# A change to a kernel

A Trainium2 kernel in Tile. Each change is traced through the code before it is run; then its result is given, and at the end why.

## The inputs

From the reference program:

~~~python
D_MODEL = 1024
BATCH = 1
SEQ = 256
DEPTH = 1
SSM_GROUP = 16
SSM_STATE = 64
SSM_WIDTH = D_MODEL // 2
SSM_GROUPS = SSM_WIDTH // SSM_GROUP
HEAD_DIM = 64
N_HEADS = D_MODEL // HEAD_DIM
N_KV = N_HEADS // 4
HPG = N_HEADS // N_KV
ATTN_WIDTH = N_HEADS * HEAD_DIM
KV_WIDTH = N_KV * HEAD_DIM
CMP_BLOCK = 32
CMP_STRIDE = 16
CMP_HIDDEN = 4 * HEAD_DIM
SLC_BLOCK = 64
SLC_TOPK = 16
WINDOW = 512
Q_CHUNK = 64
FORCED_SCORE = 1e4
IN_WIDTH = ATTN_WIDTH + 6 * KV_WIDTH + 3 * N_HEADS + SSM_WIDTH + 2 * D_MODEL
N_GROUPS = 4
EXP_PER_GROUP = 8
N_EXPERTS = N_GROUPS * EXP_PER_GROUP
TOPK_IN_GROUP = 2
D_EXPERT = D_MODEL // 4
MOE_BLOCK = 128
EPS = 1e-6
NEG = -1e30
kernel_name = "hybrid_s5_nsa_hmoe_adaln"
~~~

The reference program's inputs, by name, type and shape:

~~~text
x: float32 [1, 256, 1024]
c: float32 [1, 1024]
ada_w: float32 [1, 1024, 6144]
ada_b: float32 [1, 6144]
norm1_g: float32 [1, 1024]
w_in: float32 [1, 1024, 5168]
ssm_lam_re: float32 [1, 32, 64]
ssm_lam_im: float32 [1, 32, 64]
ssm_log_dt: float32 [1, 32]
ssm_b_re: float32 [1, 32, 64, 16]
ssm_b_im: float32 [1, 32, 64, 16]
ssm_c_re: float32 [1, 32, 16, 64]
ssm_c_im: float32 [1, 32, 16, 64]
ssm_d: float32 [1, 32, 16]
ssm_w_glu: float32 [1, 512, 512]
ssm_w_o: float32 [1, 512, 1024]
nsa_cmp_pos: float32 [1, 2, 32, 64]
nsa_cmp_w1: float32 [1, 2, 2048, 256]
nsa_cmp_w2: float32 [1, 2, 256, 64]
nsa_w_o: float32 [1, 1024, 1024]
w_out: float32 [1, 1024, 1024]
norm2_g: float32 [1, 1024]
moe_w_group: float32 [1, 1024, 4]
moe_b_group: float32 [1, 4]
moe_w_expert: float32 [1, 1024, 32]
moe_b_expert: float32 [1, 32]
moe_w_gate: float32 [1, 32, 1024, 256]
moe_w_up: float32 [1, 32, 1024, 256]
moe_w_down: float32 [1, 32, 256, 1024]
final_g: float32 [1024]
~~~

## The kernel

This version passes the check below. Parts that the changes do not touch are left out, as marked.

~~~python
import math
from contextlib import ExitStack, nullcontext
import concourse.bass as bass
import concourse.tile as tile
from concourse import mybir
from concourse.bass import ds
from concourse._compat import with_exitstack
F32 = mybir.dt.float32
F32R = mybir.dt.float32r
BF16 = mybir.dt.bfloat16
AF = mybir.ActivationFunctionType
ALU = mybir.AluOpType
AX = mybir.AxisListType
PSUM = bass.MemoryType.PSUM
# ... lines 15 to 23 left out
NW = 4
QUADS = [(e, 4, 32) for e in range(NW, NE, 4)]
BLOCKS = QUADS[:2] + [(0, 2, 64)] + QUADS[2:3] + [(2, 2, 64)] + QUADS[3:]
# ... lines 27 to 41 left out
WIN = ["ks", "kw", "vs", "vw", "q0", "q1", "q2", "q3",
       "ga0", "gs0", "ga1", "gs1", "ga2", "gs2", "ga3", "gs3"]
@with_exitstack
def hybrid(ctx: ExitStack, tc: tile.TileContext, A, out, dbg=None, stop=None):
    nc = tc.nc
    V, S, G, T = nc.vector, nc.scalar, nc.gpsimd, nc.tensor
# ... lines 48 to 53 left out
    ringA = ctx.enter_context(tc.tile_pool(name="ringA", bufs=NA))
# ... lines 55 to 59 left out
    def room(name, e, shape, pool=None):
# ... lines 61 to 65 left out
        for s_ in shape:
            n *= s_
# ... lines 68 to 72 left out
        def tile(self, shape, dt, name, tag):
            return proj.tile(shape, dt, name=name, tag=self.tag_)
    def load(src, shape, name, pool=None):
        v = room(name, "", shape, pool)
        nc.sync.dma_start(v, src)
        return v
    prs = ctx.enter_context(ExitStack())
    proj = prs.enter_context(tc.tile_pool(name="proj", bufs=1))
# ... lines 81 to 93 left out
    for b in range(2):
        nc.sync.dma_start(x[:, b], A["x"][b])
        if b == 0:
            nc.sync.dma_start(pk[:, 0:NPK0], A["pk"][:, 0:NPK0])
    pkb = pp.tile([128, 1024], F32, name="pkb")
    win = {}
    def load_win(nm):
        if nm not in win:
            win[nm] = load(A["win"][WIN.index(nm)], [8, 256], f"win_{nm}")
    ada1, slab = [], []
    set_rings([Late("whi"), Late("wlo")] + [ringA] * NA)
    for k in range(8):
        ada1.append(load(A["adat"][k], [8, 256], f"ada1_{k}"))
        if k == 1:
            nc.sync.dma_start(pkb, A["pk"][:, NPK1:NPK])
        if k == 6:
            nc.sync.dma_start(pk[:, NPK0:NPK1], A["pk"][:, NPK0:NPK1])
        if k % 2 == 0:
            two = room("slab", k, [2, 1024])
        nc.sync.dma_start(two[:, k % 2], A["w4"][k])
        slab.append(two[:, k % 2])
    rb = cp.tile([1, 36], F32, name="rb")
    nc.sync.dma_start(rb, A["rb"])
# ... lines 117 to 150 left out
    V.tensor_scalar(maskc1, cend, tq, NEG, op0=ALU.is_gt, op1=ALU.mult)
    V.memset(maskc1[:, 15:16], NEG)
    rowv = cp.tile([128, 1], F32, name="rowv")
    V.tensor_scalar(rowv, tq, 31.0, None, op0=ALU.is_ge)
# ... lines 155 to 165 left out
    for b in range(2):
        V.tensor_scalar(tok1[:, b], tq.to_broadcast([128, 2]), 128.0 * b + 1.0, None, op0=ALU.add)
    def rsqrt1(o, last, part, pool, nm):
# ... lines 169 to 171 left out
        V.tensor_scalar(v_, last, part, 1.0 / D, op0=ALU.add, op1=ALU.mult)
        V.tensor_scalar(h_, last, part, -0.5 / D, op0=ALU.add, op1=ALU.mult)
        V.tensor_scalar(o.bitcast(I32), v_.bitcast(I32), -0.5, 1597463007.0, op0=ALU.mult, op1=ALU.add)
        for _ in range(3):
# ... lines 176 to 181 left out
    V.tensor_scalar(ct, ct, 0.5, 0.5, op0=ALU.mult, op1=ALU.add)
    V.tensor_mul(ct, ct, P("c"))
    V.tensor_copy(csb, ct.unsqueeze(2).to_broadcast([128, 8, 32]))
# ... lines 185 to 200 left out
    def mod_sum(slot, vec, k, tag):
        pm_k = bank(f"pm{vec}{k}", tag)
        for j in range(2):
            for t in range(4):
                T.matmul(pm_k[32 * t:32 * t + 32, 0:256], lhsT=csb[:, 2 * t + j], rhs=slot[:, 2 * t + j], start=j == 0, stop=j == 1, tile_position=(0, 32 * t))
# ... lines 206 to 215 left out
    hTh = proj.tile([128, 8, 256], F32R, name="hTh", tag="hTh")
    hTl = proj.tile([128, 8, 256], F32R, name="hTl", tag="hTl")
    whi = proj.tile([128, 2, 1024], F32R, name="whi", tag="whi")
# ... lines 219 to 225 left out
    def split(src, nm, npart=2):
# ... lines 227 to 240 left out
        T.matmul(o, lhsT=ah, rhs=bh, start=start, stop=False)
        T.matmul(o, lhsT=ah, rhs=bl, start=False, stop=False)
        pe_last[0] = T.matmul(o, lhsT=al, rhs=bh, start=False, stop=stop)
    ADA = {"vc": 8, "ks": 9, "kw": 10, "vs": 11, "vw": 12, "ng": 13, "gs1": 14, "gs3": 15,
           "q0": 16, "gs0": 17, "q1": 18, "ga0": 19, "q2": 20, "ga1": 21, "q3": 22, "ga2": 23}
    SUM = {"ga0": 16, "q2": 17, "ga1": 18, "gs2": 19, "ga2": 20, "ga3": 21, "nwo1": 22, "nwo3": 23}
    def tick(nm):
        while mod_due:
            with tc.issue_after(pe_last[0].ins):
                mod_end(*mod_due.pop(0))
        if nm in ADA:
            with tc.issue_after((pool_last if ADA[nm] > 15 else pe_last)[0].ins):
                ada_next(ADA[nm])
        if nm in SUM:
# ... lines 255 to 257 left out
    def proj_T(nm):
# ... lines 259 to 261 left out
        for k in range(8):
            for m in range(2):
                c = slice(128 * m, 128 * m + 128)
                mm3(o[:, m], w[k][0][:, c], w[k][1][:, c], hTh[:, k], hTl[:, k], k + m == 0, k + m == 8)
        tick(nm if nm != "q0" else "")
        return o
    def proj_N(nm):
# ... lines 269 to 271 left out
        for k in range(8):
            for b in range(2):
                sl = slice(128 * b, 128 * b + 128)
# ... lines 275 to 281 left out
    def ada_next(sl):
        if sl < 16:
            p_ = mod_sum(load(A["adat"][sl], [8, 256], f"ada_{sl}"), 2, sl - 8, "s")
            if early[0]:
                mod_due.append(p_)
# ... lines 287 to 290 left out
        for h in range(2):
            w = adt[:, h]
            G.dma_start(w, A["adat"][sl][:, 4 * h:4 * h + 4])
# ... lines 294 to 301 left out
    def ada_sum(sl):
        with tc.issue_after(pe_last[0].ins):
# ... lines 304 to 312 left out
    def rows(p_):
# ... lines 314 to 316 left out
        hfs.append(hf)
# ... lines 318 to 322 left out
    for k in range(8):
        if k < 6:
            pms.append(mod_sum(ada1[k + 2], 0, k + 2, "s"))
# ... lines 326 to 360 left out
        V.tensor_scalar(ebits, n_, 127.0, 8388608.0, op0=ALU.add, op1=ALU.mult)
        V.tensor_scalar(r_, q_, -1.0, 1.0, op0=ALU.mult, op1=ALU.add)
        V.reciprocal(r_, r_)
        V.scalar_tensor_tensor(r_, q_, 1.0, r_, op0=ALU.add, op1=ALU.mult)
# ... lines 365 to 376 left out
    V.tensor_scalar(q_, r_, 0.25, None, op0=ALU.mult)
# ... lines 378 to 383 left out
        V.scalar_tensor_tensor(sn, sn, a_, sh_, op0=ALU.add, op1=ALU.mult)
        V.scalar_tensor_tensor(cs_, cs_, b_, sh_, op0=ALU.add, op1=ALU.mult)
    V.scalar_tensor_tensor(sn, sn, 1.0, q_, op0=ALU.add, op1=ALU.mult)
    V.scalar_tensor_tensor(cs_, cs_, -0.5, sh_, op0=ALU.add, op1=ALU.mult)
    V.tensor_scalar(cs_, cs_, 1.0, None, op0=ALU.add)
    for _ in range(2):
        V.tensor_mul(q_, sn, sn)
        V.scalar_tensor_tensor(sn, sn, 2.0, cs_, op0=ALU.mult, op1=ALU.mult)
# ... lines 392 to 425 left out
    def bc(a):
        return a.unsqueeze(2).to_broadcast([128, 16, 16])
# ... lines 428 to 439 left out
    for hv in range(2):
        ps_, cs = slice(64 * hv, 64 * hv + 64), slice(16 * hv, 16 * hv + 16)
        for r in range(2):
            S.copy(B0[ps_, :, r, cs], cur[r][ps_])
    for j in range(4):
# ... lines 445 to 448 left out
        for hv in range(2):
            ps_ = slice(64 * hv, 64 * hv + 64)
# ... lines 451 to 453 left out
    for gq in range(8):
        pst = bank(f"pst{gq}", "pt").rearrange("p (a b) -> p a b", a=4)
        for i in range(4):
            T.transpose(pst[:, i], bw[:, 2 * gq + i // 2, i % 2], ident)
        S.copy(Wt[:, 2 * gq:2 * gq + 2].rearrange("p a b c -> p (a b) c"), pst)
    pwt = pp.tile([128, 2, 4, 2, 16], F32, name="pwt")
    def times(o, a, b):
        n = b.shape[1]
        p1, p2 = pwt[:, 0, 0:n], pwt[:, 1, 0:n]
        for p_, r in ((p1, 0), (p2, 1)):
            V.tensor_tensor(p_, a[:, r].unsqueeze(1).unsqueeze(2).to_broadcast([128, n, 2, 16]), b, op=ALU.mult)
# ... lines 465 to 467 left out
    later.enter_context(tc.issue_after(rows_last[0].ins))
# ... lines 469 to 481 left out
    for i_ in range(3):
# ... lines 483 to 485 left out
        V.tensor_copy(aS[:, i_, 0], sq[:, 0:1].to_broadcast([128, 2, 16]))
# ... lines 487 to 503 left out
    for j in range(5):
# ... lines 505 to 508 left out
        for hv in range(2):
            ps_ = slice(64 * hv, 64 * hv + 64)
# ... lines 511 to 514 left out
    G.tensor_mul(skip, ident[0:32, 0:32].unsqueeze(1).to_broadcast([32, 16, 32]), P("dskip")[0:32].unsqueeze(2).to_broadcast([32, 16, 32]))
    G.memset(Tt, 0.0)
    pst = bank("pst2", "pt").rearrange("p (a b) -> p a b", a=4)
    for gi in range(4):
        for r in range(3):
            for q in range(4):
                gp = 4 * gi + q
                if r < 2:
                    T.matmul(pst[32 * q:32 * q + 32, gi], lhsT=B0[:, gp, r], rhs=Vc[:, gp, r, 0:128], start=r == 0, stop=False, tile_position=(0, 32 * q))
                else:
                    T.matmul(pst[32 * q:32 * q + 32, gi, 0:32], lhsT=ident[0:32, 0:32], rhs=skip[:, gp], start=False, stop=True, tile_position=(0, 32 * q))
    cws = [load(A["cw1"][n], [8, 256], f"cw1_{n}") for n in range(2)]
    prep.close()
    adar = ctx.enter_context(tc.tile_pool(name="adar", bufs=1))
    adt = adar.tile([128, 2048], F32, name="adt", tag="w").rearrange("p (h t n) -> p h t n", h=2, t=4)
    ringE = ctx.enter_context(tc.tile_pool(name="ringE", bufs=NE_))
# ... lines 531 to 539 left out
    def sc8(a):
        return a.unsqueeze(3).to_broadcast([128, 2, 16, 8])
    sctv = [sp.tile([128, 2, 16, 8], F32, name=f"sctv{i}") for i in range(2)]
    def scan():
        for k in range(1, 8):
            for gh in range(2):
                e, sa, sb, g_ = (G, sct, sct2, slice(0, 10)) if gh == 0 else (V, *sctv, slice(10, 16))
# ... lines 547 to 557 left out
        for i_, d in enumerate((1, 2, 4)):
# ... lines 559 to 561 left out
            G.tensor_mul(ra, aS[:, i_, 0].unsqueeze(3).to_broadcast([128, 2, 16, n_]), R[:, 0:2, :, 1:1 + n_])
            G.tensor_mul(rb_, aS[:, i_, 1].unsqueeze(3).to_broadcast([128, 2, 16, n_]), R[:, 1:3, :, 1:1 + n_])
# ... lines 564 to 575 left out
    at = ap_.enter_context(tc.tile_pool(name="at", bufs=1))
# ... lines 577 to 582 left out
    for i, nm in enumerate(("kc", "vc")):
# ... lines 584 to 597 left out
    with tc.issue_after(kv_last.ins):
# ... lines 599 to 603 left out
        V.tensor_scalar(tmp, tmp, 0.044715, 1.0, op0=ALU.mult, op1=ALU.add)
        V.tensor_mul(tmp, tmp, ps_)
        S.activation(tmp2, tmp, AF.Tanh, scale=GELU_C)
        V.scalar_tensor_tensor(o, tmp2, 1.0, ps_, op0=ALU.add, op1=ALU.mult)
# ... lines 608 to 611 left out
    def keys(nm, offs):
        o = proj_T(nm)
        for gp in range(2):
            own = slice(64 * gp, 64 * gp + 64)
            for b in range(2):
                src = o[own, :, 128 * b:128 * b + 128]
                for hv in range(2):
                    hs = slice(64 * hv, 64 * hv + 64)
                    dst = KS[hs].rearrange("p (m two) t -> p m two t", two=2)[:, :, gp, offs[b]:offs[b] + 128]
                    S.copy(dst, src)
                V.tensor_sub(KL[own].rearrange("p (m two) t -> p m two t", two=2)[:, :, gp, offs[b]:offs[b] + 128], src,
                             f32(KS[own].rearrange("p (m two) t -> p m two t", two=2)[:, :, gp, offs[b]:offs[b] + 128]))
    keys("ks", (128, 0))
    pc = psb.tile([128, 512], F32, name="pc", tag="pt", bufs=2)
    for n in range(4):
        if n > 1:
            cws.append(load(A["cw1"][n], [8, 256], f"cw1_{n}"))
# ... lines 629 to 631 left out
        for kd in range(2):
# ... lines 633 to 636 left out
            else:
                V.tensor_tensor(blk[:, kd, :, :, 0:15], k8[:, 4 * (n % 2):4 * (n % 2) + 4, :, n // 2:n // 2 + 15],
                                P("pos")[:, 4 * n:4 * n + 4].unsqueeze(2).unsqueeze(3).to_broadcast([128, 4, 4, 15]), op=ALU.add)
        for c in range(4):
            for kd in range(2):
                T.matmul(pc[64 * kd:64 * kd + 64, 0:256], lhsT=blk[:, kd, c].rearrange("p g n -> p (g n)"), rhs=cw[:, 4 * kd + c],
                         start=n + c == 0, stop=n + c == 6, tile_position=(0, 64 * kd))
# ... lines 644 to 659 left out
    for g in range(4):
        gs = slice(64 * (g % 2), 64 * (g % 2) + 64)
# ... lines 662 to 683 left out
    for i, nm in enumerate(("vs", "vw")):
        o = proj_N(nm)
        S.copy(vv[:, i], o)
    wng = load(A["wng"], [8, 48], "wng")
# ... lines 688 to 698 left out
    V.tensor_scalar(gt, gt, 0.5, 0.5, op0=ALU.mult, op1=ALU.add)
# ... lines 700 to 707 left out
    def outputs(o, hb, tl):
        for jj in range(4):
            for m in range(3):
                for q in range(4):
# ... lines 712 to 717 left out
                    y_last[0] = T.matmul(dst, lhsT=lw, rhs=rw, start=m == 0, stop=m == 2, tile_position=(0, 32 * q))
# ... lines 719 to 722 left out
        of = o.rearrange("p m t -> p (m t)")
# ... lines 724 to 728 left out
    with tc.issue_after(y_last[0].ins):
        q0 = proj_T("q0")
# ... lines 731 to 735 left out
    for i, vec in enumerate((2, 5)):
        nc.sync.dma_start(gb[i], A["ada_b"][:, 1024 * vec:1024 * vec + 1024].to_broadcast([128, 1024]))
# ... lines 738 to 743 left out
    def glu():
        wg_ = load(A["glu"], [4, 512], "glu")
        zs = []
        for mh in range(2):
            wg = split(wg_[:, :, 256 * mh:256 * mh + 256], f"glu{mh}", 1)
            zs.append(mmtile(f"z{mh}").rearrange("p (m t) -> p m t", m=2))
            for k in range(4):
                for m in range(2):
                    c = slice(128 * m, 128 * m + 128)
                    mm3(zs[mh][:, m], wg[k][0][:, c], wg[k][1][:, c], yTh[:, k], yTl[:, k], k + m == 0, k + m == 4)
        for mh in range(2):
# ... lines 755 to 757 left out
            S.activation(za, flat(zs[mh]), AF.Tanh, scale=0.5)
# ... lines 759 to 767 left out
    def ssm_out(n):
        gate(f"gs{n}")
        t = tg[f"gs{n}"]
        w = split(load(A["wso"][n], [4, 256], f"wso{n}"), f"wso{n}", 1)
        o = mmtile(f"p2_{n}").rearrange("p (m t) -> p m t", m=2)
        for k in range(4):
            for m in range(2):
                c = slice(128 * m, 128 * m + 128)
                mm3(o[:, m], w[k][0][:, c], w[k][1][:, c], yTh[:, k], yTl[:, k], k + m == 0, k + m == 4)
        V.scalar_tensor_tensor(t, t, 1.0, flat(o), op0=ALU.add, op1=ALU.mult)
    FILL = ((lambda: ssm_out(0),), (lambda: gate("ga0"), lambda: ssm_out(1)), (lambda: gate("ga1"), lambda: ssm_out(2)),
            (lambda: gate("ga2"), lambda: gate("ga3"), lambda: ssm_out(3)))
    for qc in range(4):
        G2_, ip = qc // 2, qc % 2
        o = proj_T(f"q{qc}") if qc else q0
        QS = aw.tile([128, 2, 2, 256], F32R, name=f"QS{qc}", tag="QS", bufs=2)
        for gp in range(2):
            own, oth = slice(64 * gp, 64 * gp + 64), slice(64 - 64 * gp, 128 - 64 * gp)
            S.copy(QS[own, :, gp], o[own])
            V.tensor_sub(QS[oth, :, gp], o[own], f32(QS[own, :, gp]))
        if qc == 0:
            tick("q0")
# ... lines 790 to 793 left out
        for ii in range(2):
            for gp in range(2):
                g = 2 * G2_ + gp
                h = 4 * g + 2 * ip + ii
                own = slice(64 * gp, 64 * gp + 64)
# ... lines 799 to 802 left out
                def score(s_, t0, c0, n, masks):
                    T.matmul(s_[:, 0:n], lhsT=QS[:, ii, gp, t0:t0 + 128], rhs=KS[:, g, c0:c0 + n], start=True, stop=False)
                    T.matmul(s_[:, 0:n], lhsT=QS[:, ii, gp, t0:t0 + 128], rhs=KL[:, g, c0:c0 + n], start=False, stop=False)
                    for z, (a_, b_, m_) in enumerate(masks):
                        T.matmul(s_[:, a_:b_], lhsT=identb, rhs=m_, start=False, stop=z == len(masks) - 1)
# ... lines 808 to 839 left out
            for z, (kd, kb, c0, q0) in enumerate(((0, 0, 0, 0), (1, 0, 256, 0), (0, 1, 512, 128), (1, 1, 640, 128))):
                for gp in (1, 0):
                    g = 2 * G2_ + gp
                    with nullcontext() if gp else tc.issue_after(pv.ins):
                        pv = T.matmul(po[64 * gp:64 * gp + 64, ii, q0:256], lhsT=vv[:, kd, kb, 64 * g:64 * g + 64], rhs=pTs[gp][:, c0:c0 + 256 - q0],
                                      start=z + ii == 0, stop=False, tile_position=(0, 64 * gp))
        cst = aw.tile([128, 2, 4], F32, name=f"cst{qc}", tag="cst", bufs=2)
        cst2 = aw.tile([128, 2, 4], F32, name=f"cst2{qc}", tag="cst2", bufs=2)
        V.tensor_reduce(cst, SC, axis=AX.X, op=ALU.max)
        V.tensor_tensor(SC, SC, cst.unsqueeze(3).to_broadcast([128, 2, 4, 16]), op=ALU.subtract)
        S.activation(SC, SC, AF.Exp, scale=0.125)
        V.tensor_reduce(cst, SC, axis=AX.X, op=ALU.add)
# ... lines 852 to 856 left out
        V.tensor_tensor(SC, SC, cst2.unsqueeze(3).to_broadcast([128, 2, 4, 16]), op=ALU.mult)
# ... lines 858 to 862 left out
        for ii in range(2):
            for gp in range(2):
                T.matmul(po[64 * gp:64 * gp + 64, ii], lhsT=vcz[:, G2_, 2 * ii + gp], rhs=pTc, start=False, stop=ii == 1, tile_position=(0, 64 * gp))
# ... lines 866 to 869 left out
    nwo = [load(A["nwo"][m], [8, 256], f"nwo{m}") for m in range(3)]
# ... lines 871 to 876 left out
    ringD = ctx.enter_context(tc.tile_pool(name="ringD", bufs=ND))
    nwo.append(load(A["nwo"][3], [8, 256], "nwo3", ringD))
    wout = [load(A["wout"][n], [8, 256], f"wout{n}", ringD if n < 2 else None) for n in range(4)]
# ... lines 880 to 882 left out
    g1b, g2b = gb
    wr = P("wr").rearrange("p (k e) -> p k e", k=8)
    wrs = mp.tile([128, 8, 36], F32, name="wrs")
    V.tensor_tensor(wrs, wr, G2.unsqueeze(2).to_broadcast([128, 8, 36]), op=ALU.mult)
    mgh = mg.tile([128, 8, 256], F32R, name="mgh")
    mgl = mg.tile([128, 8, 256], F32R, name="mgl")
    for m4 in range(4):
# ... lines 890 to 892 left out
        for k in range(8):
            for m in range(2):
                c = slice(128 * m, 128 * m + 128)
                mm3(o1[:, m], w1s[k][0][:, c], w1s[k][1][:, c], oTh[:, k], oTl[:, k], k + m == 0, k + m == 8)
        tick(f"nwo{m4}")
        V.scalar_tensor_tensor(ta, ta, 1.0, flat(o1), op0=ALU.add, op1=ALU.mult)
# ... lines 899 to 912 left out
    ringF = ctx.enter_context(tc.tile_pool(name="ringF", bufs=NF, side="right"))
    pbs.close()
    pm_ = ctx.enter_context(tc.tile_pool(name="pm_", bufs=1, space=PSUM))
# ... lines 916 to 918 left out
    def x2_T(n, b, xT):
        px = pm_.tile([128, 2, 128], F32, name=f"px{n}{b}", tag=f"acc{n % 2}{b}")
# ... lines 921 to 923 left out
        pl_due.append((n, b, xT))
# ... lines 925 to 927 left out
    for n in range(4):
        wo = split(wout[n], f"wout{n}")
        cs = slice(256 * n, 256 * n + 256)
        tmp = mg.tile([128, 2, 256], F32, name=f"x2t{n}", tag="x2t", bufs=1)
        xT = mg.tile([128, 2, 256], F32, name=f"xT{n}", tag="xT", bufs=2)
        for b in range(2):
            sl = slice(128 * b, 128 * b + 128)
# ... lines 935 to 937 left out
            with tc.issue_after(pe_last[0].ins):
                if pl_due:
                    x2_logits(*pl_due.pop(0))
                if px_due:
                    x2_T(*px_due.pop(0))
# ... lines 943 to 945 left out
            px_due.append((n, b, xT))
    x2_T(*px_due.pop(0))
    while pl_due:
        x2_logits(*pl_due.pop(0))
    acc = [[pm_.tile([128, 512], F32, name=f"acc{b}{h}", tag=f"acc{b}{h}") for h in range(2)] for b in range(2)]
    with tc.issue_after(pe_last[0].ins):
        for h in range(2):
            for b in range(2):
                T.matmul(acc[b][h], lhsT=perm, rhs=x[:, b, 512 * h:512 * h + 512], start=True, stop=False)
    dbg("x2", x)
    if stop == "x2":
        return
    rq = ctx.enter_context(ExitStack())
    rp = rq.enter_context(tc.tile_pool(name="rp", bufs=1, side="right"))
    mo = cp
    low8 = wr.rearrange("p k e -> p (k e)")[:, 0:64].rearrange("p (i j) -> p i j", i=8)
    V.tensor_tensor(low8, desc.unsqueeze(1).to_broadcast([128, 8, 8]), desc.unsqueeze(2).to_broadcast([128, 8, 8]), op=ALU.is_gt)
    rstd2 = rp.tile([128, 2], F32, name="rstd2")
    part = rp.tile([128, 2], F32, name="part")
    V.tensor_reduce(part, ss2[:, :, 0:3], axis=AX.X, op=ALU.add)
    V.tensor_scalar(part, part, D * EPS, None, op0=ALU.add)
    for b in range(2):
        rsqrt1(rstd2[:, b:b + 1], ss2[:, b, 3:4], part[:, b:b + 1], rp, f"r2{b}")
    lg = rp.tile([128, 2, 36], F32, name="lg")
    for b in range(2):
        V.scalar_tensor_tensor(lg[:, b], plg[:, b], rstd2[:, b:b + 1], rbias, op0=ALU.mult, op1=ALU.add)
    pas.close()
    pmr = ctx.enter_context(tc.tile_pool(name="pmr", bufs=1, space=PSUM, side="right"))
    for h in range(2):
        for b in range(2):
            f_ = slice(512 * h, 512 * h + 512)
            S.activation(x[:, b, f_], x[:, b, f_], AF.Copy, scale=rstd2[:, b:b + 1])
    def rt_(name, shape):
        return rp.tile([128, 2] + shape, F32, name=name)
    def bc3(a_, n):
        return a_.unsqueeze(2).to_broadcast([128, 2, n])
    def rank(vals, n, nm):
        cmp_ = csb.rearrange("p a b -> p (a b)")[:, 0:4 * n * n].rearrange("p (b i z j) -> p b i z j", b=2, i=n, z=2)
        r_ = rt_("rank" + nm, [n])
        one, oth = vals.unsqueeze(3).to_broadcast([128, 2, n, n]), vals.unsqueeze(2).to_broadcast([128, 2, n, n])
        V.tensor_tensor(cmp_[:, :, :, 1], one, oth, op=ALU.is_equal)
        V.tensor_tensor(cmp_[:, :, :, 0], one, oth, op=ALU.is_lt)
        V.tensor_tensor(cmp_[:, :, :, 1], cmp_[:, :, :, 1], low8[:, 0:n, 0:n].unsqueeze(1).to_broadcast([128, 2, n, n]), op=ALU.mult)
        V.tensor_reduce(r_, cmp_.rearrange("p b i z j -> p b i (z j)"), axis=AX.X, op=ALU.add)
        return r_
    gl = lg[:, :, 0:4]
    grank, goh, em, el = rank(gl, 4, "g"), rt_("goh", [4]), rt_("em", [4, 8]), rt_("el", [8])
    V.tensor_scalar(goh, grank, 0.5, None, op0=ALU.is_lt)
    gob = goh.unsqueeze(3).to_broadcast([128, 2, 4, 8])
    V.tensor_tensor(em, lg[:, :, 4:36].rearrange("p b (g e) -> p b g e", g=4), gob, op=ALU.mult)
    V.tensor_reduce(el, em.rearrange("p b g e -> p b e g"), axis=AX.X, op=ALU.add)
    erank, sel, msel = rank(el, 8, "e"), rt_("sel", [8]), rt_("msel", [32])
    V.tensor_scalar(sel, erank, 1.5, None, op0=ALU.is_lt)
    rw = mo.tile([128, 2, 2, 32], F32, name="rw")
    rk1, wsel = rw[:, 0], rw[:, 1]
    mselb = rp.tile([128, 2, 32], BF16, name="mselb")
    for m_ in (mselb, msel):
        V.tensor_tensor(m_.rearrange("p b (g e) -> p b g e", g=4), sel.unsqueeze(2).to_broadcast([128, 2, 4, 8]), gob, op=ALU.mult)
    prk = pmr.tile([128, 512], F32, name="prk", tag="dn1")[:, 0:96].rearrange("p (a e) -> p a e", a=3)
    T.matmul(prk[:, 0], lhsT=ltri, rhs=mselb[:, 0], start=True, stop=False)
    T.matmul(prk[:, 1], lhsT=ltri, rhs=mselb[:, 1], start=False, stop=False)
    T.matmul(prk[:, 1], lhsT=onesb, rhs=mselb[:, 0], start=False, stop=False)
    T.matmul(prk[:, 2], lhsT=onesb, rhs=mselb[:, 0], start=False, stop=False)
    T.matmul(prk[:, 2], lhsT=onesb, rhs=mselb[:, 1], start=False, stop=True)
    V.scalar_tensor_tensor(rk1[:, :, 0:NW], prk[:, 0:2, 0:NW], 1.0, msel[:, :, 0:NW], op0=ALU.add, op1=ALU.mult)
    V.scalar_tensor_tensor(rk1[:, :, NW:NE], prk[:, 0:2, NW:NE], CAP - 31.0, msel[:, :, NW:NE], op0=ALU.add, op1=ALU.mult)
    room_ = proj.tile([128, 2048], F32, name="room_", tag="wlo")
    xe = room_[:, 0:1024].rearrange("p (k s) -> p k s", k=8)
    O2 = room_[:, 1024:1536].rearrange("p (h b s) -> p h b s", h=2, b=2)
    OT2 = room_[:, 1536:2048].rearrange("p (h d) -> p h d", h=2)
    ty2 = g1b.rearrange("p (h d) -> p h d", h=2)
    count, due, dve_last, dve_half, act_last = [0], [], [None], [None], [None]
    def masks(i):
        e0, n, s_ = BLOCKS[i]
        O4 = O2[:, i % 2].rearrange("p b (e s) -> p b e s", e=n)
        for b in range(2):
            V.tensor_tensor(O4[:, b], rk1[:, b, e0:e0 + n].unsqueeze(2).to_broadcast([128, n, s_]), itok1[:, CAP - s_:CAP].unsqueeze(1).to_broadcast([128, n, s_]), op=ALU.is_equal)
        return O2[:, i % 2]
    own = mo.tile([128, 3, 4], F32, name="own")
    V.memset(own, 0.0)
# ... lines 1026 to 1032 stand in the diff
    t2 = pk[:, 0:512].rearrange("p (h d) -> p h d", h=2)
# ... lines 1034 to 1043 stand in the diff
                S.activation(xe[:, k, 0:S_], pg[:, k % 2, 0:S_], AF.Identity, bias=sh2[:, k:k + 1], scale=G2[:, k:k + 1])
            else:
# ... lines 1046 to 1051 stand in the diff
            T.matmul(pm, lhsT=O[:, b, 0:M], rhs=mt[:, b], start=b == 0, stop=b == 1)
        ws = mw.tile([128, 2], F32, name=f"ws{nm}", tag="ws", bufs=4)
        wt = mw.tile([128, 4], F32, name=f"wt{nm}", tag="wt")
        V.tensor_mul(wt[0:M], pm[:, 0:4], mine[0:M])
# ... lines 1056 to 1100 stand in the diff
                    zs = slice(256 * z, 256 * z + 256) if last else slice(0, 512)
                    for b in range(2):
# ... lines 1103 to 1111 stand in the diff
        V.tensor_reduce(gm, gl, axis=AX.X, op=ALU.max)
        V.tensor_tensor(gtmp, gl, bc3(gm, 4), op=ALU.subtract)
        S.activation(gtmp, gtmp, AF.Exp)
        V.tensor_scalar(o1, erank, 0.5, None, op0=ALU.is_lt)
        V.tensor_sub(o2, sel, o1)
        V.tensor_reduce(m1, el, axis=AX.X, op=ALU.max)
        V.tensor_tensor(etmp, o2, el, op=ALU.mult)
        V.tensor_reduce(m2, etmp, axis=AX.X, op=ALU.add)
        V.tensor_sub(m2, m2, m1)
        S.activation(m2, m2, AF.Exp)
        V.tensor_reduce(gsum, gtmp, axis=AX.X, op=ALU.add)
        V.reciprocal(gsum, gsum)
        V.tensor_scalar(m1, m2, 1.0, None, op0=ALU.add)
        V.reciprocal(m1, m1)
        V.tensor_mul(m1, m1, gsum)
        V.tensor_mul(m2, m2, m1)
        V.tensor_tensor(o1, o1, bc3(m1, 8), op=ALU.mult)
        V.tensor_tensor(o2, o2, bc3(m2, 8), op=ALU.mult)
        V.tensor_add(o1, o1, o2)
        V.tensor_tensor(wsel.rearrange("p b (g e) -> p b g e", g=4), o1.unsqueeze(2).to_broadcast([128, 2, 4, 8]), gob, op=ALU.mult)
        meta = mo.tile([128, 2, 8, 5], F32, name="meta")
        V.tensor_copy(meta[:, :, :, 0:4], wsel.rearrange("p b (q e) -> p b q e", e=4))
        V.tensor_copy(meta[:, :, :, 4], tok1[:, :, 0:1].to_broadcast([128, 2, 8]))
        dbg("rk1", rk1)
        dbg("wsel", wsel)
        cnt = mo.tile([128, 32], I32, name="cnt")
        last_ = rp.tile([128, 32], F32, name="last_")
        V.tensor_copy(last_[:, 0:NW], prk[:, 2, 0:NW])
        V.tensor_scalar(last_[:, NW:NE], prk[:, 2, NW:NE], CAP - 32.0, None, op0=ALU.add)
        V.tensor_copy(cnt, last_)
        cmx = mo.tile([128, 1], I32, name="cmx")
        V.tensor_reduce(cmx, last_, axis=AX.X, op=ALU.max)
# ... lines 1144 to 1174 stand in the diff
    rstd3 = mo.tile([128, 2], F32, name="rstd3")
    part3 = mo.tile([128, 2], F32, name="part3")
    def squares():
        for h in range(2):
            for b in range(2):
                S.activation(room_[:, 512 * b:512 * b + 512], acc[b][h], AF.Square, accum_out=ss3[:, b, h:h + 1])
            if h == 0:
                V.tensor_scalar(part3, ss3[:, :, 0], D * EPS, None, op0=ALU.add)
    with tc.issue_after(act_last[0].ins):
        squares()
    cmax = nc.values_load(cmx[0:1, 0:1], min_val=0, max_val=256 + CAP - 32)
    with tc.If(cmax > CAP):
        with tc.For_i(0, NE) as e:
            ce = nc.values_load(cnt[0:1, ds(e, 1)], min_val=0, max_val=256 + CAP - 32)
            for blk_ in range(1, 256 // CAP + 1):
                with tc.If(ce > CAP * blk_):
                    nm = f"g{blk_}"
                    gu_ = [load(A["egu"][ds(e, 1), :, 4 * h:4 * h + 4].rearrange("o p k n -> p (o k) n"), [4, 512], f"gu{nm}{h}") for h in range(2)]
                    dn_ = load(A["edn"][ds(e, 1)].rearrange("o p k n -> p (o k) n"), [2, 1024], f"ed{nm}")
                    rc = mw.tile([128, 2, 2, 1], F32, name=f"rc{nm}", tag="rc")
                    V.tensor_copy(rc, rw[:, :, :, ds(e, 1)])
                    V.tensor_scalar(rc[:, 0], rc[:, 0], -float(CAP * blk_), None, op0=ALU.add)
                    gm_ = mw.tile([128, 2, 5], F32, name=f"gm{nm}", tag="gm")
                    V.tensor_copy(gm_[:, :, 0:1], rc[:, 1])
                    for z in (1, 3):
# ... lines 1200 to 1211 stand in the diff
    ov = out[0].rearrange("(b p) d -> b p d", b=2)
    for b, c0, n in ((0, 0, 512), (0, 512, 512), (1, 0, 512), (1, 512, 512)):
        c, a_ = slice(c0, c0 + n), acc[b][c0 // 512][:, c0 % 512:c0 % 512 + n]
        if (b, c0) == (1, 0):
            S.activation(x[:, b, c], a_, AF.Copy, scale=rstd3[:, b:b + 1])
            G.tensor_mul(x[:, b, c], x[:, b, c], fg[:, c])
        else:
            V.scalar_tensor_tensor(x[:, b, c], a_, rstd3[:, b:b + 1], fg[:, c], op0=ALU.mult, op1=ALU.mult)
        nc.sync.dma_start(ov[b][:, c], x[:, b, c])
    return
def _lay(i):
    import numpy as np
    def kp(a):
        return a.reshape(-1, 128).T
    pk = {}
    pk["c"] = kp(i["c"][0])
    pk["ada_b"] = kp(i["ada_b"][0])[:, [*range(16), *range(24, 40), *range(16, 24), *range(40, 48)]]
    pk["n1g"] = kp(i["norm1_g"][0])
    pk["n2g"] = kp(i["norm2_g"][0])
    pk["lam_re"] = kp(i["ssm_lam_re"][0].reshape(-1))
    pk["lam_im"] = kp(i["ssm_lam_im"][0].reshape(-1))
    pk["log_dt"] = kp(np.repeat(i["ssm_log_dt"][0], 64))
    for n in ("re", "im"):
        pk["b_" + n] = i["ssm_b_" + n][0].reshape(16, 128, 16).transpose(1, 0, 2).reshape(128, 256)
        pk["c_" + n] = i["ssm_c_" + n][0].transpose(0, 2, 1).reshape(16, 128, 16).transpose(1, 0, 2).reshape(128, 256)
    pk["dskip"] = np.tile(i["ssm_d"][0].reshape(16, 32).T, (4, 1))
    pk["pos"] = kp(i["nsa_cmp_pos"][0].reshape(-1))
    w2 = i["nsa_cmp_w2"][0].reshape(2, 2, 128, 64).transpose(0, 2, 1, 3)
    pk["w2k"] = np.concatenate([w2[0], w2[0]], axis=-1).reshape(128, 256)
    pk["w2v"] = w2[1].reshape(128, 128)
    pk["wr"] = np.concatenate([i["moe_w_group"][0], i["moe_w_expert"][0]], axis=1).reshape(8, 128, 36).transpose(1, 0, 2).reshape(128, 288)
    o = {"pk": np.concatenate([pk[n] for n in _PK], axis=1)}
    w = i["w_in"][0]
    qc = [w[:, (8 * g + 4 * gp + ii) * 64:(8 * g + 4 * gp + ii) * 64 + 64] for g in range(2) for ii in range(4) for gp in range(2)]
    q = np.concatenate(qc, axis=1)
    cols = {"u0": w[:, 2608:2864], "u1": w[:, 2864:3120]}
    for n, nm in enumerate(("kc", "vc", "ks", "vs", "kw", "vw")):
        cols[nm] = w[:, 1024 + 256 * n:1280 + 256 * n]
    for n in range(4):
        cols[f"q{n}"] = q[:, 256 * n:256 * n + 256]
        cols[f"ga{n}"] = w[:, 3120 + 256 * n:3376 + 256 * n]
        cols[f"gs{n}"] = w[:, 4144 + 256 * n:4400 + 256 * n]
    o["w4"] = np.stack([cols[n].reshape(8, 128, 256) for n in WIN4]).transpose(1, 2, 0, 3).reshape(8, 128, 1024)
    o["win"] = np.stack([cols[n].reshape(8, 128, 256).transpose(1, 0, 2) for n in WIN])
    o["wng"] = w[:, 2560:2608].reshape(8, 128, 48).transpose(1, 0, 2)
    o["cw1"] = i["nsa_cmp_w1"][0].reshape(2, 4, 4, 128, 256).transpose(1, 3, 0, 2, 4).reshape(4, 128, 8, 256)
    o["glu"] = i["ssm_w_glu"][0].reshape(4, 128, 512).transpose(1, 0, 2)
    o["wso"] = i["ssm_w_o"][0].reshape(4, 128, 4, 256).transpose(2, 1, 0, 3)
    nw = i["nsa_w_o"][0].reshape(2, 2, 4, 64, 4, 256)
    o["nwo"] = nw.transpose(4, 1, 3, 0, 2, 5).reshape(4, 128, 8, 256)
    o["wout"] = i["w_out"][0].reshape(8, 128, 4, 256).transpose(2, 1, 0, 3)
    gu = np.concatenate([i["moe_w_gate"][0].reshape(32, 8, 128, 256), i["moe_w_up"][0].reshape(32, 8, 128, 256)], axis=-1)
    o["egu"] = gu.transpose(0, 2, 1, 3)
    o["edn"] = i["moe_w_down"][0].reshape(32, 2, 128, 1024).transpose(0, 2, 1, 3)
    n = (NE - NW) // 4
    o["egq"] = gu[NW:].reshape(n, 4, 8, 128, 512).transpose(0, 2, 3, 1, 4)
    o["edq"] = i["moe_w_down"][0][NW:].reshape(n, 4, 2, 128, 4, 256).transpose(0, 4, 3, 1, 2, 5).reshape(n, 4, 128, 8, 256)
    o["rb"] = np.concatenate([i["moe_b_group"][0], i["moe_b_expert"][0]])[None]
    aw = i["ada_w"][0].reshape(8, 128, 6, 8, 128)
    two = [aw[:, :, (v, v + 1)][:, :, :, k].reshape(8, 128, 256) for v in (0, 3) for k in range(8)]
    one = [aw[:, :, v, 2 * n:2 * n + 2].reshape(8, 128, 256) for v in (2, 5) for n in range(4)]
    o["adat"] = np.stack([a.transpose(1, 0, 2) for a in two + one])
    o["x"] = i["x"][0].reshape(2, 32, 4, 1024).transpose(0, 2, 1, 3).reshape(2, 128, 1024)
    o["ada_b"] = i["ada_b"]
    o["fg"] = i["final_g"][None]
    return {n: np.ascontiguousarray(a) for n, a in o.items()}
def kernel(**inputs):
    import numpy as _np
    import concourse.bacc as _bacc
    import concourse.tile as _tile
    from concourse import mybir as _mybir
    from concourse.bass_utils import run_bass_kernel_spmd as _run
    nc = _bacc.Bacc("TRN2", target_bir_lowering=False, num_devices=1)
    arrays, A = {}, {}
    for name, a in _lay({n: _np.asarray(v) for n, v in inputs.items()}).items():
        arrays[f"in_{name}_dram"] = a
        A[name] = nc.dram_tensor(f"in_{name}_dram", a.shape, _mybir.dt.from_np(a.dtype), kind="ExternalInput").ap()
    out = nc.dram_tensor("out_0_dram", (1, L, D), F32, kind="ExternalOutput").ap()
    with _tile.TileContext(nc, schedule_with_timeline_sim=True) as tc:
        hybrid(tc, A, out)
    r = _run(nc, [arrays], core_ids=[0])
    return r.results[0]["out_0_dram"]
~~~

## The check

Each version is built for the chip and then run in the instruction-level simulator with its race detector on. The run must end, and the outputs must be finite and agree with the reference within bounds. A version can fail by a data race, a semaphore race, a deadlock, NaN or inf, wrong values, a read of memory that it has not written, or a refusal by the build. The simulator fills memory that was never written with NaN and refuses most reads of bytes that still belong to an earlier tile. Tile gives a tile its slot at its first write; tiles of one tag take their slots in the order in which the code first writes them, while other ready work may be reordered; a deadlock over slots is found when the kernel is built. The race detector takes semaphore waits and drains, with what follows from them, as order. Queue order serves between TensorE's matmuls and transposes, except in the row-tile case below; on another engine it does not order a compute instruction's write after an earlier compute instruction's read, whatever the distance. It also counts as data races, when nothing orders them, two engines on one PSUM bank and 32-partition quadrant, reads included; two matmuls from different row tiles of one tiling mode into one bank and quadrant; and two Pool instructions in which different Q7 cores both read or both write the same 16 partitions, the cores being counted from each operand's start partition. A wait on an engine's compute instruction covers its earlier compute instructions. Most reads of SBUF or PSUM bytes last written under another tensor's name are refused, padding included.

## Change 1, to the kernel above

~~~diff
--- before.py
+++ after.py
@@ -1026,7 +1026,7 @@
     for e in range(4):
         V.memset(own[64 * (e % 2):64 * (e % 2) + 64, e // 2, e:e + 1], 1.0)
         V.memset(own[32 * e:32 * e + 32, 2, e:e + 1], 1.0)
-    O_ = masks(0)
+    O_ = [masks(0)]
     mgs.close()
     mx = ctx.enter_context(ExitStack())
     mw = mx.enter_context(tc.tile_pool(name="mw", bufs=2))
@@ -1034,10 +1034,10 @@
     ringG = mx.enter_context(tc.tile_pool(name="ringG", bufs=NG))
     rest = rings[turn[0] % 6:] + rings[:turn[0] % 6]
     set_rings([adar, Late("hTh"), Late("hTl")] + rest[:4] + [ringD] + [ringF] * NF + [ringD] * 2 + rest[4:] + [Late("whi")] + [ringG] * NG)
-    def gather(O, S_, nm):
+    def gather(O, S_, nm, second="gu"):
         for k in range(8):
             if k % 2 == 0:
-                pg = pmr.tile([128, 512], F32, name=f"pg{nm}{k}", tag=("pg", "gu")[k // 2 % 2])[:, 0:256].rearrange("p (k s) -> p k s", k=2)
+                pg = pmr.tile([128, 512], F32, name=f"pg{nm}{k}", tag=("pg", second)[k // 2 % 2])[:, 0:256].rearrange("p (k s) -> p k s", k=2)
             for b in range(2):
                 T.matmul(pg[:, k % 2, 0:S_], lhsT=x[:, b, 128 * k:128 * k + 128], rhs=O[:, b, 0:S_], start=b == 0, stop=b == 1)
             if k % 2:
@@ -1046,6 +1046,8 @@
                 dve_last[0] = V.tensor_scalar(xe[:, k, 0:S_], pg[:, k % 2, 0:S_], G2[:, k:k + 1], sh2[:, k:k + 1], op0=ALU.mult, op1=ALU.add)
             if k == 3:
                 dve_half[0] = dve_last[0]
+            if k % 2:
+                yield
     def slots(M, O, mt, mine, nm):
         pm = pmr.tile([128, 512], F32, name=f"pmeta{nm}", tag="pg")[0:M, 0:5]
         for b in range(2):
@@ -1056,45 +1058,52 @@
         V.tensor_reduce(ws[0:M, 0:1], wt[0:M], axis=AX.X, op=ALU.add)
         V.tensor_copy(ws[0:M, 1:2], pm[:, 4:5])
         return ws
-    def ffn_block(n_e, s_, ws, wgu, wdn, nm, last, then=None):
+    def ffn_block(n_e, s_, ws, wgu, wdn, nm, last, pieces=None, then=None):
         M = s_ * n_e
         gu = pmr.tile([128, 512], F32, name=f"gu{nm}", tag="gu")
         for k in range(8):
-            if last and due and k == 4:
-                due.pop()()
+            if pieces and k in (0, 2, 4):
+                for _ in range(2 if k == 0 else 1):
+                    next(pieces)
             for e in range(n_e):
                 r = slice(s_ * e, s_ * e + s_)
                 gl_ = T.matmul(gu[r], lhsT=xe[:, k, r], rhs=wgu(e, k), start=k == 0, stop=k == 7, tile_position=(0, s_ * e))
-        if due:
-            with tc.issue_after(gl_.ins):
-                due.pop()()
+        ws = ws()
         OT = OT2[:, count[0] % 2]
         V.tensor_scalar(OT[0:M], itok1[0:M], ws[0:M, 1:2], None, op0=ALU.is_equal)
         t = t2[:, count[0] % 2]
         count[0] += 1
+        back = None
+        if due:
+            with tc.issue_after(gl_.ins):
+                back = due.pop()()
         S.activation(t[0:M], gu[0:M, 0:256], AF.Tanh, scale=0.5)
         V.scalar_tensor_tensor(t[0:M], t[0:M], 1.0, gu[0:M, 0:256], op0=ALU.add, op1=ALU.mult)
         V.tensor_tensor(t[0:M], t[0:M], gu[0:M, 256:512], op=ALU.mult)
         if then:
             then()
+        if back:
+            back()
         pa_ = pmr.tile([128, 512], F32, name=f"pa{nm}", tag="dn1")[:, 0:256].rearrange("p (c t) -> p c t", c=2)
         for c in range(2):
             T.transpose(pa_[:, c, 0:M], t[0:M, 128 * c:128 * c + 128], ident[0:M, 0:M])
         ac = mw.tile([128, 2, 128], F32, name=f"ac{nm}", tag="ac")
         S.activation(ac[:, :, 0:M], pa_[:, :, 0:M], AF.Copy, scale=0.5)
         nz = 2 if n_e == 4 else 1
-        for h in range(2):
-            dn = (pmr if h else pm_).tile([128, 512], F32, name=f"dn{nm}{h}", tag=f"dn{h}")
-            ty = ty2[:, h]
-            for z in range(nz):
-                zs = slice(512 // nz * z, 512 // nz * (z + 1))
-                for c in range(2):
-                    for e in range(n_e):
-                        r = slice(s_ * e, s_ * e + s_)
-                        T.matmul(dn[r, zs], lhsT=ac[:, c, r], rhs=wdn(e, c, nz * h + z), start=c == 0, stop=c == 1, tile_position=(0, s_ * e))
-                if last or z == nz - 1:
-                    zs = zs if last else slice(0, 512)
-                    act_last[0] = V.scalar_tensor_tensor(ty[0:M, zs], dn[0:M, zs], ws[0:M, 0:1], g2b[0:M, 512 * h + zs.start:512 * h + zs.stop], op0=ALU.mult, op1=ALU.mult)
+        def down():
+            for h in range(2):
+                dn = (pmr if h else pm_).tile([128, 512], F32, name=f"dn{nm}{h}", tag=f"dn{h}")
+                ty = ty2[:, h]
+                for z in range(nz):
+                    zs = slice(512 // nz * z, 512 // nz * (z + 1))
+                    for c in range(2):
+                        for e in range(n_e):
+                            r = slice(s_ * e, s_ * e + s_)
+                            T.matmul(dn[r, zs], lhsT=ac[:, c, r], rhs=wdn(e, c, nz * h + z), start=c == 0, stop=c == 1, tile_position=(0, s_ * e))
+                    if last or z == nz - 1:
+                        zs = zs if last else slice(0, 512)
+                        act_last[0] = V.scalar_tensor_tensor(ty[0:M, zs], dn[0:M, zs], ws[0:M, 0:1], g2b[0:M, 512 * h + zs.start:512 * h + zs.stop], op0=ALU.mult, op1=ALU.mult)
+            return sums
         def sums():
             for h in range(2):
                 for z in range(2 if last else 1):
@@ -1103,9 +1112,9 @@
                         sl = slice(128 * b, 128 * b + 128)
                         T.matmul(acc[b][h][:, zs], lhsT=OT[0:M, sl], rhs=ty2[0:M, h, zs], start=False, stop=last and z == 1)
         if last:
-            sums()
+            down()()
         else:
-            due.append(sums)
+            due.append(down)
     def weights():
         gm, gtmp, gsum, m1, m2 = rt_("gm", []), rt_("gtmp", [4]), rt_("gsum", []), rt_("m1", []), rt_("m2", [])
         o1, o2, etmp = rt_("o1", [8]), rt_("o2", [8]), rt_("etmp", [8])
@@ -1144,31 +1153,45 @@
         return meta, cnt, cmx
     def prepared(i):
         e0, n_e, _ = BLOCKS[i]
-        gather(O_, 128, f"q{i}")
-        if i == 0:
+        if i:
+            for _ in gather(O_[0], 128, f"q{i}"):
+                pass
+        else:
             with tc.issue_after(dve_half[0].ins):
                 rest_.append(weights())
             rq.close()
-        return slots(128, O_, rest_[0][0][:, :, e0 // 4], own[:, 2 if n_e == 4 else e0 % 4 // 2], f"q{i}")
-    rest_, wss = [], []
+        return slots(128, O_[0], rest_[0][0][:, :, e0 // 4], own[:, 2 if n_e == 4 else e0 % 4 // 2], f"q{i}")
+    rest_, wss, edn = [], [], {}
+    def downs(i):
+        e0, n_e, _ = BLOCKS[i]
+        if n_e == 2:
+            w = [load(A["edn"][e0 + e], [2, 1024], f"ed{e0 + e}") for e in range(n_e)]
+            edn[i] = lambda e, c, q: w[e][:, c, 512 * q:512 * q + 512]
+        else:
+            w = [load(A["edq"][(e0 - NW) // 4, q], [8, 256], f"eq{e0}{q}") for q in range(4)]
+            edn[i] = lambda e, c, q: w[q][:, 2 * e + c]
     for i, (e0, n_e, s_) in enumerate(BLOCKS):
         last = i == len(BLOCKS) - 1
-        if last:
-            fg = load(A["fg"].to_broadcast([128, 1024]), [1024], "fg")
         if n_e == 2:
             egu = [[load(A["egu"][e0 + e][:, 4 * h:4 * h + 4], [4, 512], f"gu{e0 + e}{h}") for h in range(2)] for e in range(n_e)]
-            edn = [load(A["edn"][e0 + e], [2, 1024], f"ed{e0 + e}") for e in range(n_e)]
         else:
-            egu = [load(A["egq"][(e0 - NW) // 4, k], [4, 512], f"gq{e0}{k}") for k in range(8)]
-            edn = [load(A["edq"][(e0 - NW) // 4, q], [8, 256], f"eq{e0}{q}") for q in range(4)]
-        if i == 0:
-            wss.append(prepared(0))
-        if not last:
-            with tc.issue_after(dve_last[0].ins):
-                O_ = masks(i + 1)
+            egu = []
+            for k in range(8):
+                if last and k == 4:
+                    fg = load(A["fg"].to_broadcast([128, 1024]), [1024], "fg")
+                egu.append(load(A["egq"][(e0 - NW) // 4, k], [4, 512], f"gq{e0}{k}"))
+        for j in ([i - 1] if i else []) + ([i] if last else []):
+            downs(j)
         wgu = (lambda e, k: egu[e][k // 4][:, k % 4]) if n_e == 2 else lambda e, k: egu[k][:, e]
-        wdn = (lambda e, c, q: edn[e][:, c, 512 * q:512 * q + 512]) if n_e == 2 else lambda e, c, q: edn[q][:, 2 * e + c]
-        ffn_block(n_e, s_, wss[i], wgu, wdn, f"q{e0}", last, None if last else lambda: wss.append(prepared(i + 1)))
+        pieces = None if i else gather(O_[0], 128, "q0", "dn1")
+        def mine():
+            if not i:
+                wss.append(prepared(0))
+            if not last:
+                with tc.issue_after(dve_last[0].ins):
+                    O_[0] = masks(i + 1)
+            return wss[i]
+        ffn_block(n_e, s_, mine, wgu, lambda e, c, q, i=i: edn[i](e, c, q), f"q{e0}", last, pieces, None if last else lambda: wss.append(prepared(i + 1)))
     _, cnt, cmx = rest_[0]
     set_rings([ringF])
     ss3 = mo.tile([128, 2, 2], F32, name="ss3")
@@ -1200,12 +1223,14 @@
                         V.tensor_copy(gm_[:, :, z:z + 2], tok1)
                     O = O2[:, 0]
                     V.tensor_tensor(O[:, :, 0:64], rc[:, 0].to_broadcast([128, 2, 64]), itok1[:, 0:64].unsqueeze(1).to_broadcast([128, 2, 64]), op=ALU.is_equal)
-                    gather(O, 64, nm)
+                    for _ in gather(O, 64, nm):
+                        pass
                     for b in range(2):
                         for h in range(2):
                             V.tensor_copy(ty2[:, b], acc[b][h])
                             T.matmul(acc[b][h], lhsT=ident, rhs=ty2[:, b], start=True, stop=False)
-                    ffn_block(1, 64, slots(64, O, gm_, own[:, 0], nm), lambda e_, k: gu_[k // 4][:, k % 4], lambda e_, c, q: dn_[:, c, 512 * q:512 * q + 512], nm, True)
+                    ws_ = slots(64, O, gm_, own[:, 0], nm)
+                    ffn_block(1, 64, lambda: ws_, lambda e_, k: gu_[k // 4][:, k % 4], lambda e_, c, q: dn_[:, c, 512 * q:512 * q + 512], nm, True)
         squares()
     for b in range(2):
         rsqrt1(rstd3[:, b:b + 1], ss3[:, b, 1:2], part3[:, b:b + 1], mo, f"r3{b}")
~~~

### Trace

1. The diff by hunk.
- H1: `O_` becomes a one-element list.
- H2/H3: `gather` becomes a generator that yields after each odd k. The second PSUM tag is a parameter.
- H4: in `ffn_block`, `ws` is a callable, and `pieces` interleaves the gather with the gu matmuls. The down projection becomes the closure `down`, popped in the next block after `gl_`. `sums` runs as `back()` after `then()`. Touched: `ac` (pool `mw`, bufs=2), `ws` (bufs=4), `OT2`, `ty2`, and tags dn0, dn1, pg, gu.
- H5: the last block runs `down()()`; the others queue `down`.
- H6: the loads of down weights for block i-1 are issued after the gu loads of block i, `fg` moves between k=3 and k=4 of the last block, and block 0 gathers through "pg" and "dn1".
- H7: the overflow branch exhausts the generator and wraps `ws_`.

2. Generator in block 0. k=0 calls `next` twice, which traces gather k=0..3. k=2 traces gather 4,5 and k=4 traces gather 6,7. That is four calls for four yields, so no StopIteration arises. The gu matmul k reads `xe[:, k]`: k=0..3 follow call 2, k=4,5 follow call 3, k=6,7 follow call 4. Each read has its write traced earlier. `dve_half` is set at gather k=3 and `dve_last` at k=6, both before `mine()` uses them.

3. Tag "dn1" in block 0, where `prk` also lives. Pool `pmr` has bufs=1. The gather tag is `("pg", second)[k // 2 % 2]`: k=0 pg, k=2 dn1, k=4 pg, k=6 dn1. `prk = pmr.tile([128, 512], F32, name="prk", tag="dn1")` is written first and owns the single dn1 slot. Tile releases a tile only after all its accessors have run. The readers of `prk` are the two `rk1` instructions and, inside `weights()`, `V.tensor_copy(last_[:, 0:NW], prk[:, 2, 0:NW])` and `V.tensor_scalar(last_[:, NW:NE], prk[:, 2, NW:NE], CAP - 32.0, ...)`. So the first matmul into `pgq02` must wait for these two VectorE reads of `prk`.

4. What do those two reads wait for? `prepared(0)` traces `weights()` under `with tc.issue_after(dve_half[0].ins):`. That adds an ordering edge to `dve_half` from every instruction the block traces on the same engine, VectorE, and both `last_` instructions are among them. `dve_half[0] = dve_last[0]` is taken at k == 3. `dve_last` is assigned only in the else branch of `if k % 2`, so at k=3 it is the instruction of k=2: `V.tensor_scalar(xe[:, k, 0:S_], pg[:, k % 2, 0:S_], G2..., sh2...)`, which reads `pgq02[:, 0]`.

5. The chain in full:
- (a) the matmul into `pgq02` (gather k=2) needs the dn1 slot;
- (b) the slot is freed by the release of `prk`;
- (c) the release needs the `last_` reads of `prk`;
- (d) these are ordered after `dve_half`;
- (e) `dve_half` reads `pgq02`, written by (a).

Can reordering break it? The data inputs of the `last_` reads are ready early, since `prk` is complete after five matmuls, but edge (d) is explicit and holds them back. `prk` is written before `pgq02` in code order, so the slot order is fixed as well. In the earlier version the k=2 tile used tag "gu", whose slot had no earlier holder in the printed lines, and `prk` was followed on dn1 only by `paq4`, traced after `weights()`. The change puts `pgq02` between them. No printed line gives dn1 a second slot: `prk`, `pa_`, `dn` and `pg` carry no `bufs` argument. This is a cycle over a slot on every schedule, and such a cycle is found when the kernel is built.

6. Was "gu" usable instead in block 0, and do later gathers conflict? For i≥1, `gather` runs inside `then()` with tag "gu", after `V.tensor_tensor(t[0:M], t[0:M], gu[0:M, 256:512], ...)`, the last read of `gu`. The slot passes in order, and that holds for the middle block i=4 and for the gather of the last block.

7. dn1 order in later blocks: `pa` of block i-1, then `dn{i-1}1` (from `down` in block i), then `pa` of block i. `pa` is released by its copy into `ac`. `dn1` is released by the `scalar_tensor_tensor` into `ty`. Neither waits on a later dn1 tile.

8. Lifetimes of deferred operands.
- `ac` of block i-1 is read by `down` in block i, before `ac` of block i is written; two slots cover this.
- `ws` of block i-1 is read in block i while `ws` i is live and `ws` i+1 is made in `then()`: three of four slots.
- `OT2[:, count % 2]`: block i writes half i%2, `back()` reads half (i-1)%2 in the same block, and that half is next written in block i+1.
- `ty2`: `down` of i-1 writes it and `back()` reads it before the next `down`. In the last block the order is down(i-1), sums(i-1), down(i), sums(i), so each sum sees its own data.

9. Masks. `mine()` in block 0 runs `prepared(0)`, whose `slots` reads `O_[0]` = masks(0), and only then replaces it with masks(1) in half 1. In block i, masks(i+1) overwrites the half of masks(i-1), last read in `then()` of block i-2, while the half of masks(i) was read in `then()` of block i-1. `prepared(i+1)` then reads the new mask. The closures `wgu` and `mine` are called within their own trip, and `edn[i]` is bound by `i=i` and filled by `downs(i-1)` before the pop.

10. Accumulation. `due` is empty after the last block because it pops one and queues none. The `acc` matmuls keep `start=False` after the initial `start=True`, with `stop` on the final sums. With `n_e == 4`, the `dn` groups z=0 and z=1 run one after the other as before, so no open group has its bits cleared.

11. Weight rings. Down weights of block i-1 now sit behind the gu weights of block i in load order, which matches the new order of use. `fg` stays live to the end while 4+4+4 more loads follow it. The bodies of `room` and `set_rings` and the ring sizes are left out, so that slot count cannot be formed.

12. Weighing. Steps 6 to 10 close on printed lines, and step 11 is undecided. Step 5 finds a cycle that is certain on every schedule and arises in block 0, ahead of any ring question and before any value is computed: `pgq02` waits for `prk`, whose last readers are queued behind the reader of `pgq02`. The forecast is a deadlock over the dn1 slot, reported at build.

Verdict before the run: it deadlocks (chance of passing: 6 in 100).

### Result

The version deadlocked.

~~~text
DeadlockException: Deadlock detected!
Tile gu11_4683 (needed by I-4684, InstDMACopy from kernel.py::77) is waiting for a slot of tag 'hTl' of pool 'proj' (bufs=1); all of that tag's slots are held by gq42_4366.
Tile gq121_4799 (needed by I-4800, InstDMACopy from kernel.py::77) is waiting for a slot of tag 'w' of pool 'ringF' (bufs=5); all of that tag's slots are held by gq80_4533, gq81_4535, gq82_4537, gq83_4539, gq84_4541.
Tile gq120_4797 (needed by I-4798, InstDMACopy from kernel.py::77) is waiting for a slot of tag 'w' of pool 'ringD' (bufs=3); all of that tag's slots are held by gq47_4376, gq85_4543, gq86_4545.
Tile eq80_4685 (needed by I-4686, InstDMACopy from kernel.py::77) is waiting for a slot of tag 'w' of pool 'ringA' (bufs=5); all of that tag's slots are held by gq43_4368, gq44_4370, gq45_4372, gq46_4374, gq87_4547.
Tile ed1_4815 (needed by I-4816, InstDMACopy from kernel.py::77) is waiting for a slot of tag 'w' of pool 'ringE' (bufs=1); all of that tag's slots are held by eq40_4549.
Tile gu20_4913 (needed by I-4914, InstDMACopy from kernel.py::77) is waiting for a slot of tag 'whi' of pool 'proj' (bufs=1); all of that tag's slots are held by eq41_4551.
Tile gu21_4915 (needed by I-4916, InstDMACopy from kernel.py::77) is waiting for a slot of tag 'w' of pool 'ringG' (bufs=3); all of that tag's slots are held by eq42_4553, eq43_4555, gu00_4677.
Tile pgq02_4386 (needed by I-4387, InstMatmult from kernel.py::1042) is waiting for a slot of tag 'dn1' of pool 'pmr' (bufs=1); all of that tag's slots are held by prk_4334.
Tile eq120_4921 (needed by I-4922, InstDMACopy from kernel.py::77) is waiting for a slot of tag 'w' of pool 'adar' (bufs=1); all of that tag's slots are held by gu01_4679.
Tile eq121_4923 (needed by I-4924, InstDMACopy from kernel.py::77) is waiting for a slot of tag 'hTh' of pool 'proj' (bufs=1); all of that tag's slots are held by gu10_4681.
[cut]
~~~

## Trying a fix

Step 5 of the trace found this fault: `pgq02_4386`, needed by the matmul I-4387 at line 1042, waits for the single `dn1` slot of `pmr`, held by `prk_4334`. The printed ring waits are downstream of it; the list is cut. The two `last_` reads must leave `weights()`.

~~~diff
--- before.py
+++ after.py
@@ -1010,4 +1010,7 @@
     V.scalar_tensor_tensor(rk1[:, :, 0:NW], prk[:, 0:2, 0:NW], 1.0, msel[:, :, 0:NW], op0=ALU.add, op1=ALU.mult)
     V.scalar_tensor_tensor(rk1[:, :, NW:NE], prk[:, 0:2, NW:NE], CAP - 31.0, msel[:, :, NW:NE], op0=ALU.add, op1=ALU.mult)
+    last_ = rp.tile([128, 32], F32, name="last_")
+    V.tensor_copy(last_[:, 0:NW], prk[:, 2, 0:NW])
+    V.tensor_scalar(last_[:, NW:NE], prk[:, 2, NW:NE], CAP - 32.0, None, op0=ALU.add)
     room_ = proj.tile([128, 2048], F32, name="room_", tag="wlo")
     xe = room_[:, 0:1024].rearrange("p (k s) -> p k s", k=8)
@@ -1145,7 +1148,4 @@
         dbg("wsel", wsel)
         cnt = mo.tile([128, 32], I32, name="cnt")
-        last_ = rp.tile([128, 32], F32, name="last_")
-        V.tensor_copy(last_[:, 0:NW], prk[:, 2, 0:NW])
-        V.tensor_scalar(last_[:, NW:NE], prk[:, 2, NW:NE], CAP - 32.0, None, op0=ALU.add)
         V.tensor_copy(cnt, last_)
         cmx = mo.tile([128, 1], I32, name="cmx")
~~~

All four readers of `prk` now stand before the gather and outside the `dve_half` edge, so `dn1` passes from `prk` to `pgq02`, `pgq06` and `paq4`. `last_` stays in the still open `rp` with an unchanged size, and `weights()` only reads it. Twenty ring slots serve loads in order of use, and `fg` keeps load index 84. The main risk is a second fault hidden behind this build stop, such as a race or a later slot wait. Chance of passing: 77 in 100.

The patched version passed the check.

The run confirms that the two `last_` reads closed the cycle, and that no other deadlock or race stops the check; the patched version was not run on a chip. The patch cures the fault and gives up no part of the change, only the place of those reads inside `weights()`. "must leave `weights()`" is too strong: it is enough here that the reads leave the `dve_half` edge, and opening the `tc.issue_after` block inside `weights()` after them would drop it too (not run). "Twenty ring slots" is false: `gq40` to `gu00` fill twenty-one before `gu01` returns to `adar`. That they serve loads in order guesses at `room`.

## Why change 1 failed

The rule comes from Tile's behaviour: a slot passes on only after all accessors of its holder have run, so no accessor of the holder may be ordered behind an accessor of the tile that needs that slot. The `tc.issue_after` edge also stands in the passing kernel, where it was harmless: the k=2 tile took tag "gu" and did not need `prk` released.

On a chip. The build stops while the instructions are being ordered, so no program exists and nothing reaches a chip.

The trace in hindsight. Steps 3 to 5 decided it.

Step 11 is false in "4+4+4 more loads follow it": the overflow branch adds `gu_` (2) and `dn_` (1) loads per `blk_` while `fg` is still unread. Step 10 misses the same branch: there `T.matmul(acc[b][h], lhsT=ident, rhs=ty2[:, b], start=True, stop=False)` opens `acc` again, so not every later `acc` matmul keeps `start=False`. Step 5's "only by `paq4`" holds only for the next tile on dn1, since the `dn` tiles with h=1 and the later `pa_` tiles also take that tag. Step 11 rested on left-out lines (`room`, ring sizes); the patched version has the same load order and passed, which settles that the rings hold no independent deadlock.

Step 9 is false in two indices. `edn[i]` is filled by `downs(i)`, in trip i+1 or, for the last block, in its own trip; `downs(i-1)` fills `edn[i-1]`. For i=1 the half that masks(2) overwrites was last read in block 0, by `pieces` and by `mine()`, and not in a `then()`. Both orders are still sound.

Step 6 asked whether "gu" was usable in block 0 and left it open: `guq4` is first written at k=0 after gather k=2 and stays open to k=7, whose `xe[:, 7]` comes from the tile made at gather k=6, and that tile would need the same slot, so a cycle is expected (not run).

To carry over. When a change puts a tile on a tag whose slots are all held, list every accessor of the tile whose slot it needs and check whether any is ordered, directly or through other instructions, by data, by `tc.issue_after` or by another slot, behind an instruction that writes or reads the new tile. Check the new tile against the next one on the tag in the same way.
